# A change to a kernel

A Trainium2 kernel in Tile for eight cores. Each change is traced through the code before it is run; then its result is given, and at the end why.

## The inputs

From the reference program:

~~~python
D_MODEL = 1024
BATCH = 1
SEQ = 4096
DEPTH = 1
MIX_WIDTH = D_MODEL
GLA_HEADS = 4
GLA_WIDTH = MIX_WIDTH // 2
GLA_DV = GLA_WIDTH // GLA_HEADS
GLA_DK = GLA_DV // 2
GLA_QK = GLA_HEADS * GLA_DK
GLA_GATE_RANK = 16
GLA_GATE_NORM = 16.0
GDN_HEADS = 4
GDN_WIDTH = MIX_WIDTH - GLA_WIDTH
GDN_DK = GDN_WIDTH // GDN_HEADS
GDN_DV = GDN_DK
CONV_WIDTH = 4
CHUNK = 64
LN_EPS = 1e-5
RMS_EPS = 1e-6
ALPHA = (2.0 * DEPTH) ** 0.25
BETA_INIT = (8.0 * DEPTH) ** -0.25
IN_SIZES = (
    GLA_QK,
    GLA_QK,
    GLA_WIDTH,
    GLA_GATE_RANK,
    GLA_WIDTH,
    3 * GDN_WIDTH,
    GDN_HEADS,
    GDN_HEADS,
    GDN_WIDTH,
)
IN_COLS = sum(IN_SIZES)
kernel_name = 'hymba_gla_gdn_deepnorm_adaln'
_first_inputs = setup_float32
_narrow_inputs = setup_float32
~~~

The reference program's inputs, by name, type and shape, before any split over the cores:

~~~text
x: bfloat16 [1, 4096, 1024]
c: bfloat16 [1, 1024]
w_ada: bfloat16 [1, 1024, 3072]
b_ada: bfloat16 [1, 3072]
w_in: bfloat16 [1, 1024, 3608]
gla_w_gate_up: bfloat16 [1, 16, 256]
gla_b_gate: bfloat16 [1, 256]
gla_norm_w: bfloat16 [1, 128]
gdn_conv_w: bfloat16 [1, 4, 1536]
gdn_a_log: bfloat16 [1, 4]
gdn_dt_bias: bfloat16 [1, 4]
gdn_norm_w: bfloat16 [1, 128]
w_out: bfloat16 [1, 1024, 1024]
ln_w: bfloat16 [1, 1024]
ln_b: bfloat16 [1, 1024]
~~~

## The kernel

This version passes the check below. Parts that the changes do not touch are left out, as marked.

~~~python
import numpy as np
import ml_dtypes
from concourse import bass, mybir
from concourse.libnrt import PhysicalAddress, get_dma_mask_from_physical, logical_to_physical_core_id
from concourse.kernels.custom_comms.mesh import tile_mesh_allgather_device, tile_mesh_alltoall_device
BF = mybir.dt.bfloat16
F32 = mybir.dt.float32
AF = mybir.ActivationFunctionType
OP = mybir.AluOpType
GROUPS = [list(range(8))]
ALPHA = 2.0 ** 0.25
MESH = ("core_a", "core_b", "hbm")
LEVELS = (2, 4, 8, 16, 32, 64)
def input_shard_spec():
    return {"w_ada": (None, None, MESH), "b_ada": (None, MESH)}
def _const_table():
    r = np.arange(128)
    p, f = r[:, None], r[None, :]
    eye = (p == f).astype(np.float32)
    cols = [
        ("I", eye),
        ("TRI", (p <= f).astype(np.float32)),
# ... lines 23 to 29 left out
    for s in LEVELS:
        m = eye + (((p // s) % 2 == 0) & ((f // s) == (p // s) + 1))
        odd = ((r // s) % 2) == 1
        cols.append((f"LM{s}", m[:, odd]))
    cols.append(("E64", (r == 64).astype(np.float32)[:, None]))
    cols.append(("PAD", np.zeros((128, 1))))
    offs, o = {}, 0
    for n, a in cols:
# ... lines 38 to 41 left out
def kernel(tc, ins, outs):
# ... lines 43 to 52 left out
    with es:
        cpool = es.enter_context(tc.sbuf_pool(name="consts", bufs=1))
        wpool = es.enter_context(tc.sbuf_pool(name="weights", bufs=1))
        hp = es.enter_context(tc.sbuf_pool(name="half", bufs=1))
        dp = es.enter_context(tc.sbuf_pool(name="dbl", bufs=2))
        psA = es.enter_context(tc.psum_pool(name="psA", bufs=3))
        drp = es.enter_context(tc.tile_pool(name="drp", bufs=1, space=bass.MemoryType.DRAM))
        psB = es.enter_context(tc.psum_pool(name="psB", bufs=5))
        cnt = [0]
        def pa(shape=(128, 512), dt=F32):
            cnt[0] += 1
            return psA.tile(list(shape), dt, name=f"pa{cnt[0]}", tag="mm")
        def pb(shape=(128, 512), dt=F32):
            cnt[0] += 1
            return psB.tile(list(shape), dt, name=f"pb{cnt[0]}", tag="mx")
        mm = nc.tensor.matmul
        act = nc.scalar.activation
        V = nc.vector
        G = nc.gpsimd
        I32 = mybir.dt.int32
        def bc(ap2, n):
            return ap2.unsqueeze(1).broadcast_to([128, n, ap2.shape[1]])
        def sb(x):
            return x.unsqueeze(2).broadcast_to([128, 4, 128])
        tiny = cpool.tile([128, 128], BF, name="tiny")
        V.memset(tiny[:], 0.0)
        ct = cpool.tile([128, table.shape[1]], BF, name="ct")
# ... lines 80 to 83 left out
        wada = hp.tile([128, 8, 384], BF, name="wada", tag="scr")
# ... lines 85 to 87 left out
        def C(n):
            o, w = offs[n]
            return ct[:, o : o + w]
        I = C("I")
        halo = hp.tile([128, 1024], BF, name="halo", tag="attT0")
        G.memset(halo[:], 0.0)
        xs = []
        def load_x(h):
            xt = cpool.tile([128, 2, 1024], BF, name=f"xt{h}")
            xs.append(xt)
            base = pid_sp * 256 + h * 2048
            nc.sync.dma_start(
                out=xt[:], in_=ins["x"][0, bass.ds(base, 256), :].rearrange("(t p) n -> p t n", p=128)
            )
# ... lines 102 to 107 left out
        wsm = wpool.tile([128, 8, 128], BF, name="wsm")
# ... lines 109 to 111 left out
        gup = wpool.tile([128, 256], BF, name="gup")
# ... lines 113 to 115 left out
        def wload(name, a, n):
            t = wpool.tile([128, 8, n], BF, name=name, tag=name)
            nc.sync.dma_start(out=t[:], in_=win[:, :, a : a + n])
            return t
        flag = cpool.tile([128, 1], F32, name="flag")
        nc.sync.dma_start(out=flag[:], in_=flags_d[bass.ds(pid_sp, 1), :, :].rearrange("a p o -> p (a o)"))
        hd = cpool.tile([128, 8], BF, name="hd")
        nc.scalar.dma_start(out=hd[:, 0:4], in_=ins["gdn_a_log"][0, :].partition_broadcast(128))
        nc.scalar.dma_start(out=hd[:, 4:8], in_=ins["gdn_dt_bias"][0, :].partition_broadcast(128))
        w_k = wload("w_k", 2064, 512)
        w_q = wload("w_q", 1552, 512)
        w_vv = wload("w_vv", 2576, 512)
        w_qkv = [w_q, w_k, w_vv]
        w_gqk = wload("w_gqk", 0, 512)
        w_v = wload("w_v", 512, 512)
        load_x(1)
        w_og = wpool.tile([128, 2, 8, 512], BF, name="w_og", tag="w_og")
        nc.sync.dma_start(out=w_og[:, 0], in_=win[:, :, 1040:1552])
        nc.sync.dma_start(out=w_og[:, 1], in_=win[:, :, 3096:3608])
        wo = wpool.tile([128, 8, 1024], BF, name="wout")
        nc.sync.dma_start(out=wo[:], in_=ins["w_out"][0].rearrange("(k p) n -> p k n", p=128))
        ptn = pb((128, 128), BF)
        nc.tensor.transpose(out=ptn[:], in_=tiny[:], identity=I)
        tinyT = cpool.tile([128, 64], F32, name="tinyT")
        V.tensor_copy(out=tinyT[:], in_=ptn[:, 0:64])
        c_sb = cpool.tile([128, 8], BF, name="c_sb")
        V.tensor_copy(out=c_sb[:], in_=ptn[:, 0:8])
        convf = tinyT[:, 12:60].rearrange("p (j c) -> p j c", j=4)
        pm = pb()
        for t in range(3):
            for k in range(8):
                mm(pm[:, t : t + 1], lhsT=wada[:, k, t * 128 : (t + 1) * 128], rhs=c_sb[:, k : k + 1],
                   start=(k == 0), stop=(k == 7))
        mod_m = cpool.tile([128, 3], F32, name="mod_m")
        V.tensor_tensor(out=mod_m[:], in0=pm[:, 0:3], in1=tinyT[:, 8:11], op=OP.add)
        mod = cpool.tile([128, 8, 3], F32, name="mod")
        tile_mesh_allgather_device(tc, mod[:], mod_m[:], "R p f -> S p R f", replica_groups=GROUPS)
        dg = wpool.tile([128, 12, 4, 128], BF, name="dg", tag="dg")
        def diag(cs):
            for c in cs:
                for j in range(4):
                    V.tensor_scalar(out=dg[:, c, j, :], in0=I, scalar1=convf[:, j, c : c + 1], scalar2=None, op0=OP.mult)
        diag((4, 5, 6, 7))
        nwh = cpool.tile([128, 2], F32, name="nwh")
        V.tensor_scalar(out=nwh[:], in0=tinyT[:, 60:62], scalar1=0.5, scalar2=None, op0=OP.mult)
        n1 = {}
        for s in LEVELS[:-1]:
            n1[s] = wpool.tile([128, 8, 128], BF, name=f"n1_{s}")
            G.tensor_copy(out=n1[s][:], in_=bc(I, 8))
        n1[64] = wpool.tile([128, 8, 64], BF, name="n1_64")
        sbd = wpool.tile([128, 2, 2, 2, 128], BF, name="sbd")
        G.memset(sbd[:], 0.0)
        qbd = wpool.tile([128, 2, 2, 256], BF, name="qbd")
        G.memset(qbd[:], 0.0)
        nexpa = cpool.tile([128, 4], F32, name="nexpa")
        act(nexpa[:], hd[:, 0:4], AF.Exp)
        V.tensor_scalar(out=nexpa[:], in0=nexpa[:], scalar1=-1.0, scalar2=None, op0=OP.mult)
        modf = mod[:].rearrange("p r t -> p (r t)")
        sc1 = cpool.tile([128, 8], F32, name="sc1")
        V.tensor_scalar(out=sc1[:], in0=modf[:, 8:16], scalar1=1.0, scalar2=None, op0=OP.add)
        shf = modf[:, 0:8]
        def scale_wout():
            gcol = cpool.tile([128, 8], BF, name="gcol")
            V.tensor_scalar(out=gcol[:], in0=modf[:, 16:24], scalar1=1.0, scalar2=None, op0=OP.add)
            grep_ = hp.tile([128, 1024], F32, name="grep", tag="EV")
            for n in range(2):
                pg = pb()
                for q in range(4):
                    mm(pg[:, q * 128 : (q + 1) * 128], lhsT=gcol[:, n * 4 + q : n * 4 + q + 1].broadcast_to([128, 128]),
                       rhs=I, start=True, stop=True)
                act(grep_[:, n * 512 : (n + 1) * 512], pg[:], AF.Copy, scale=1.0 / ALPHA)
                yield
            for k in range(8):
                G.tensor_tensor(out=wo[:, k, :], in0=wo[:, k, :], in1=grep_[:], op=OP.mult)
                yield
        rcnt = [0]
        def rsqrt(dst, x, shape):
            rcnt[0] += 1
            xi = dp.tile([128] + list(shape), F32, name=f"rqx{rcnt[0]}", tag="rqx")
            ya = dp.tile([128] + list(shape), F32, name=f"rqa{rcnt[0]}", tag="rqa")
            yb = dp.tile([128] + list(shape), F32, name=f"rqb{rcnt[0]}", tag="rqb")
            V.tensor_scalar(out=xi[:].bitcast(I32), in0=x.bitcast(I32), scalar1=1, scalar2=None, op0=OP.logical_shift_right)
            V.tensor_scalar(out=ya[:].bitcast(I32), in0=xi[:].bitcast(I32), scalar1=-1, scalar2=0x5F3759DF,
                            op0=OP.mult, op1=OP.add)
            for i in range(3):
                V.tensor_tensor(out=yb[:], in0=ya[:], in1=ya[:], op=OP.mult)
                V.scalar_tensor_tensor(out=yb[:], in0=yb[:], scalar=-0.5, in1=x, op0=OP.mult, op1=OP.mult)
                V.scalar_tensor_tensor(out=(dst if i == 2 else ya[:]), in0=yb[:], scalar=1.5, in1=ya[:],
                                       op0=OP.add, op1=OP.mult)
        st = [dict(), dict()]
        hTs = [hp.tile([128, 8, 260], BF, name=f"hT{h}") for h in range(2)]
        qkvT = hp.tile([128, 12, 256], BF, name="qkvT")
        glaqk = hp.tile([128, 2, 2, 256], BF, name="glaqk")
        def h_transpose(h):
            xt, hT = xs[h], hTs[h]
            for t in range(2):
                px = pa((128, 8, 128), BF)
                for k in range(8):
                    nc.tensor.transpose(out=px[:, k, :], in_=xt[:, t, k * 128 : (k + 1) * 128], identity=I)
                for k in range(8):
                    o = hT[:, k, 4 + t * 128 : 4 + (t + 1) * 128]
                    if k % 2 == 0:
                        V.tensor_scalar(out=o, in0=px[:, k, :], scalar1=sc1[:, k : k + 1], scalar2=shf[:, k : k + 1],
                                        op0=OP.mult, op1=OP.add)
                    else:
                        act(o, px[:, k, :], AF.Identity, bias=shf[:, k : k + 1], scale=sc1[:, k : k + 1])
                yield
            if h == 0:
                ph = pa((128, 8, 8), BF)
                for k in range(8):
                    nc.tensor.transpose(out=ph[:, k, :], in_=halo[:, k * 128 : (k + 1) * 128], identity=I[:, 0:8])
                hh = cpool.tile([128, 8, 8], F32, name="hh")
                V.tensor_tensor(out=hh[:], in0=ph[:], in1=sc1[:].unsqueeze(2).broadcast_to([128, 8, 8]), op=OP.mult)
                V.tensor_tensor(out=hh[:], in0=hh[:], in1=shf.unsqueeze(2).broadcast_to([128, 8, 8]), op=OP.add)
                V.tensor_scalar(out=hT[:, :, 0:4], in0=hh[:, :, 0:4], scalar1=flag[:], scalar2=None, op0=OP.mult)
                V.tensor_copy(out=hTs[1][:, :, 0:4], in_=hh[:, :, 4:8])
                yield
        def qkv_part(h, order):
            hT = hTs[h]
            pend = []
            def conv(c, r0, r1):
                pc = pa((128, 2, 256))
                for e, r in ((0, r0), (1, r1)):
                    for j in range(4):
                        mm(pc[:, e, :], lhsT=dg[:, c + e, j, :], rhs=r[:, 1 + j : 257 + j],
                           start=(j == 0), stop=(j == 3))
                th = dp.tile([128, 2, 256], BF, name=f"th{h}_{c}", tag="th")
                act(th[:], pc[:], AF.Tanh, scale=0.5)
                V.scalar_tensor_tensor(out=qkvT[:, c : c + 2, :], in0=th[:], scalar=1.0, in1=pc[:],
                                       op0=OP.add, op1=OP.mult)
                if c < 8:
                    sq = hp.tile([128, 2, 256], BF, name=f"sq{h}_{c}", tag=f"sq{c}")
                    G.tensor_tensor(out=sq[:], in0=qkvT[:, c : c + 2, :], in1=qkvT[:, c : c + 2, :], op=OP.mult)
                    st[h][f"sq{c}"] = sq
            for c in order:
                raws = []
                for e in range(2):
                    pr = pa((128, 260))
                    w = w_qkv[c // 4]
                    cc = (c + e) % 4
                    for k in range(8):
                        mm(pr[:], lhsT=w[:, k, cc * 128 : (cc + 1) * 128], rhs=hT[:, k, 0:260], start=(k == 0), stop=(k == 7))
                    raw = dp.tile([128, 260], BF, name=f"raw{h}_{c + e}", tag=f"raw{e}")
                    act(raw[:], pr[:], AF.Copy)
                    raws.append(raw)
                    yield
                    if e == 0 and pend:
                        conv(*pend.pop())
                        yield
                pend.append((c, raws[0], raws[1]))
            conv(*pend.pop())
            yield
        def gqk(h):
            S, hT = st[h], hTs[h]
            for i, o in ((1, 256), (0, 0)):
                pt = pa((128, 2, 256))
                for g in range(2):
                    for k in range(8):
                        mm(pt[:, g, :], lhsT=w_gqk[:, k, o + g * 128 : o + (g + 1) * 128], rhs=hT[:, k, 4:260],
                           start=(k == 0), stop=(k == 7))
                    if g == 0:
                        yield
                act(glaqk[:, i], pt[:], AF.Copy)
                yield
        def vproj(h):
            S, hT = st[h], hTs[h]
            if h == 0:
                vt = hp.tile([128, 2, 512], BF, name="vt0")[:]
            else:
                dgl = wpool.tile([128, 12, 4, 128], BF, name="dgl", tag="dg")[:].rearrange("p a b c -> p (a b c)")
                S["dgl"] = dgl
                vt = dgl[:, 0:1024].rearrange("p (a b) -> p a b", a=2)
            S["vt"] = vt
            for t in range(2):
                pv = pa()
                for k in range(8):
                    mm(pv[:], lhsT=hT[:, k, 4 + t * 128 : 4 + (t + 1) * 128], rhs=w_v[:, k, :], start=(k == 0), stop=(k == 7))
                    if k == 3:
                        yield
                act(vt[:, t, :], pv[:], AF.Copy)
                yield
        def ogproj(h):
            S, hT = st[h], hTs[h]
            if h == 0:
                sil = hp.tile([128, 2, 2, 512], BF, name="sil0")[:]
            else:
                sil = late["ln"][:, 0:4, :].rearrange("p (a b) n -> p a b n", a=2)
            S["sil"] = sil
            for t in range(2):
                for e in range(2):
                    w = w_og[:, e]
                    po = pa()
                    for k in range(8):
                        mm(po[:], lhsT=hT[:, k, 4 + t * 128 : 4 + (t + 1) * 128], rhs=w[:, k, :], start=(k == 0), stop=(k == 7))
                        if k == 3:
                            yield
                    th = dp.tile([128, 512], BF, name=f"tg{h}_{e}_{t}", tag="th")
                    act(th[:], po[:], AF.Tanh, scale=0.5)
                    V.scalar_tensor_tensor(out=sil[:, t, e, :], in0=th[:], scalar=1.0, in1=po[:], op0=OP.add, op1=OP.mult)
                    yield
        def small_gates(h):
            S, hT = st[h], hTs[h]
            ps = pa()
            for k in range(8):
                mm(ps[:, 0:256], lhsT=wsm[:, k, :], rhs=hT[:, k, 4:260], start=(k == 0), stop=(k == 7))
            smT = hp.tile([128, 256], BF, name=f"smT{h}", tag="smT")
            act(smT[:], ps[:, 0:256], AF.Identity, bias=C("E64"))
            yield
            pab = pb((128, 2, 8))
# ... lines 325 to 329 left out
            scr = hp.tile([128, 6160], BF, name=f"scr{h}", tag="scr")
            pos = [0]
            def carve(shape, dt):
                n = int(np.prod(shape)) * (2 if dt == F32 else 1)
                ap = scr[:, pos[0] : pos[0] + n]
                pos[0] += n
                assert pos[0] <= 6160
                if dt == F32:
                    ap = ap.bitcast(F32)
                if len(shape) > 1:
                    names = "abcd"[: len(shape)]
                    ap = ap.rearrange("p (" + " ".join(names) + ") -> p " + " ".join(names),
                                      **{k: v for k, v in zip(names, shape)})
                return ap
# ... lines 344 to 350 left out
            GT = carve([2, 4, 128], BF)
            S["GT"] = GT
            S["az"] = scr[:, 0:512].rearrange("p (a b c) -> p a b c", a=2, b=2)
            xa = dp.tile([128, 2, 4], F32, name=f"xa{h}", tag="xa")
            V.tensor_tensor(out=xa[:], in0=pab[:, :, 0:4], in1=bc(hd[:, 4:8], 2), op=OP.add)
            tb = dp.tile([128, 2, 4], F32, name=f"tb{h}", tag="tb")
# ... lines 357 to 362 left out
            sp = dp.tile([128, 8], F32, name=f"sp{h}", tag="sp")
            V.scalar_tensor_tensor(out=sp[:], in0=xa[:].rearrange("p t h -> p (t h)"), scalar=0.0, in1=az[:, 512:520],
                                   op0=OP.max, op1=OP.add)
            gb = dp.tile([128, 2, 4], BF, name=f"gb{h}", tag="gb")
            V.tensor_tensor(out=gb[:], in0=sp[:].rearrange("p (t h) -> p t h", t=2), in1=bc(nexpa[:], 2), op=OP.mult)
            gf = gb[:].rearrange("p t h -> p (t h)")
            gf32 = dp.tile([128, 8], F32, name=f"gf32{h}", tag="gf32")
            V.tensor_copy(out=gf32[:], in_=gf)
            for p in range(8):
                V.tensor_scalar(out=GT[:, p // 4, p % 4, :], in0=C("TRI"), scalar1=gf32[:, p : p + 1], scalar2=None, op0=OP.mult)
            be = dp.tile([128, 2, 4], F32, name=f"be{h}", tag="be")
            V.tensor_scalar(out=be[:], in0=tb[:], scalar1=0.5, scalar2=0.5, op0=OP.mult, op1=OP.add)
# ... lines 375 to 385 left out
            ed = dp.tile([128, 3, 2, 4], F32, name=f"ed{h}", tag="ed")
# ... lines 387 to 389 left out
            for t in range(2):
# ... lines 391 to 394 left out
                L = hp.tile([128, 4, 128], BF, name=f"L{h}{t}", tag=f"L{t}")
                act(L[:], pD[:], AF.Exp)
                S["L"].append(L)
                yield
            for t in range(2):
# ... lines 400 to 402 left out
                LT = hp.tile([128, 4, 128], BF, name=f"LT{h}{t}", tag=f"LT{t}")
                act(LT[:], pT[:], AF.Exp)
                S["LT"].append(LT)
                pE = pb((128, 4, 128))
                mm(pE[:], lhsT=C("ONES"), rhs=GT[:, t], start=True, stop=True)
                Et = hp.tile([128, 4, 128], BF, name=f"E{h}{t}", tag=f"E{t}")
                act(Et[:], pE[:], AF.Exp)
                S["E"].append(Et)
                yield
            b4 = b16.rearrange("p (c t) -> p c t", t=128)
# ... lines 413 to 415 left out
            def fl(t):
                return t.rearrange("p g t -> p (g t)")
# ... lines 418 to 421 left out
            dec = hp.tile([128, 2, 2], F32, name=f"dec{h}", tag=f"dec{h}")
# ... lines 423 to 425 left out
        def gla_local(h):
            S = st[h]
            e1, e2, e3, e4 = S["e"]
            V.tensor_tensor(out=e2, in0=glaqk[:, 1], in1=e2, op=OP.mult)
            for g2 in range(2):
                sl = slice(64 * g2, 64 * g2 + 64)
                V.tensor_tensor(out=qbd[sl, :, g2, :], in0=glaqk[sl, 0], in1=e1[sl], op=OP.mult)
            G.tensor_tensor(out=e4, in0=glaqk[:, 1], in1=e4, op=OP.mult)
            if h == 0:
                attT = hp.tile([128, 1024], BF, name="attT0", tag="attT0")[:].rearrange("p (a b c) -> p a b c", a=2, b=4)
                qb = hp.tile([128, 2, 256], BF, name="qb0")[:]
                upd = hp.tile([128, 2, 2, 128], BF, name="upd0")[:]
            else:
                sl1 = S["slot1"]
                attT = sl1[:, 2048:3072].rearrange("p (a b c) -> p a b c", a=2, b=4)
                qb = sl1[:, 3072:3584].rearrange("p (a b) -> p a b", a=2)
                upd = sl1[:, 3584:4096].rearrange("p (a b c) -> p a b c", a=2, b=2)
            G.tensor_tensor(out=qb, in0=glaqk[:, 0], in1=e3, op=OP.mult)
            kp, kd, vt = e2, e4, S["vt"]
            S["attT"], S["qb"], S["upd"] = attT, qb, upd
            yield
            pts = []
            for t in range(2):
                ts = slice(t * 128, (t + 1) * 128)
                pt = pb((128, 4, 128))
                for g in range(2):
                    mm(pt[:, 2 * g : 2 * g + 2, :], lhsT=kp[:, g, ts], rhs=qbd[:, g, :, ts], start=True, stop=True)
                V.tensor_tensor(out=attT[:, t], in0=pt[:], in1=bc(C("TRI"), 4), op=OP.mult)
            yield
            pkt = pb((128, 2, 2, 128), BF)
            for t in range(2):
                for g in range(2):
                    nc.tensor.transpose(out=pkt[:, t, g, :], in_=kd[:, g, t * 128 : (t + 1) * 128], identity=I)
            kdT = S["az"]
            act(kdT, pkt[:], AF.Copy)
            yield
            for t in range(2):
                pu = pb((128, 2, 256))
                for g in range(2):
                    mm(pu[:, g, :], lhsT=kdT[:, t, g, :], rhs=vt[:, t, g * 256 : (g + 1) * 256], start=True, stop=True)
                act(upd[0:64, t], pu[0:64, :, 0:128], AF.Copy)
                act(upd[64:128, t], pu[64:128, :, 128:256], AF.Copy)
            yield
            dec = S["dec"]
            EX = hp.tile([128, 8, 228], BF, name=f"EX{h}", tag="EX")
            S["EX"] = EX
            dd = dp.tile([128, 2], F32, name=f"dd{h}", tag="dd")
            V.tensor_tensor(out=dd[:], in0=dec[:, 0, :], in1=dec[:, 1, :], op=OP.mult)
            V.memset(EX[:, :, 225:228], 0.0)
            for g in range(2):
                V.scalar_tensor_tensor(out=EX[:, 4 * g : 4 * g + 4, 192:224],
                                       in0=upd[:, 0, g, :].rearrange("p (a b) -> p a b", a=4),
                                       scalar=dec[:, 1, g : g + 1],
                                       in1=upd[:, 1, g, :].rearrange("p (a b) -> p a b", a=4), op0=OP.mult, op1=OP.add)
                V.tensor_copy(out=EX[:, 4 * g : 4 * g + 4, 224:225],
                              in_=dd[:, g : g + 1].unsqueeze(1).broadcast_to([128, 4, 1]))
            yield
        GX = hp.tile([128, 2, 8, 128], BF, name="GX")
        Z = hp.tile([128, 8, 128], BF, name="Z")[:]
        mix0 = hp.tile([128, 8192], BF, name="mix0", tag="mix0")
        RHS = mix0[:, 0:2048].rearrange("p (a b c) -> p a b c", a=2, b=4)
        qE = hp.tile([128, 2, 4, 128], BF, name="qE")
        M0 = hp.tile([128, 4, 128], BF, name="M0")
        GA, X = GX[:, 0], GX[:, 1]
        def split(tl, s, par):
            return tl.rearrange("p q (b e s) -> p q b e s", e=2, s=s)[:, :, :, par, :]
        def gdn_local(h):
            S = st[h]
            ed, be = S["ed"], S["be"]
            if h == 0:
                KQ = mix0[:, 2048:4096].rearrange("p (a b c) -> p a b c", a=2, b=4)
                UW = mix0[:, 4096:6144].rearrange("p (a b c) -> p a b c", a=2, b=4)
                MTQ = mix0[:, 6144:8192].rearrange("p (z a b c) -> p z a b c", z=2, a=2, b=4)
            else:
                sl0 = wpool.tile([128, 8, 512], BF, name="slot0", tag="w_q")[:].rearrange("p a b -> p (a b)")
                sl1 = wpool.tile([128, 8, 512], BF, name="slot1", tag="w_k")[:].rearrange("p a b -> p (a b)")
                S["slot1"] = sl1
                KQ = sl0[:, 0:2048].rearrange("p (a b c) -> p a b c", a=2, b=4)
                UW = sl0[:, 2048:4096].rearrange("p (a b c) -> p a b c", a=2, b=4)
                MTQ = sl1[:, 0:2048].rearrange("p (z a b c) -> p z a b c", z=2, a=2, b=4)
            if h == 0:
                B0 = hp.tile([128, 4, 128], BF, name="B00")[:]
            else:
                need("v1")
                B0 = S["dgl"][:, 1024:1536].rearrange("p (a b) -> p a b", a=4)
            MT, QpT = MTQ[:, 0], MTQ[:, 1]
            S["KQ"], S["UW"], S["MT"], S["QpT"], S["B0"] = KQ, UW, MT, QpT, B0
            pss = pb((128, 2, 8))
            for c in (4, 6):
                for e in range(2):
                    for t in range(2):
                        mm(pss[:, t, c + e : c + e + 1], lhsT=S[f"sq{c}"][:, e, t * 128 : (t + 1) * 128],
                           rhs=C("ONES")[:, 0:1], start=True, stop=True)
            ssk = dp.tile([128, 2, 4], F32, name=f"ssk{h}", tag="ssk")
            V.tensor_scalar(out=ssk[:], in0=pss[:, :, 4:8], scalar1=4e-6, scalar2=None, op0=OP.add)
            rk2 = dp.tile([128, 2, 4], F32, name=f"rk2{h}", tag="rk2")
            V.reciprocal(out=rk2[:], in_=ssk[:])
            brk2 = dp.tile([128, 2, 4], F32, name=f"brk2{h}", tag="brk2")
            V.tensor_tensor(out=brk2[:], in0=be[:], in1=rk2[:], op=OP.mult)
            nb = dp.tile([128, 2, 4], F32, name=f"nb{h}", tag="nb")
            V.tensor_scalar(out=nb[:], in0=brk2[:], scalar1=-1.0, scalar2=None, op0=OP.mult)
            for t in range(2):
                ts = slice(t * 128, (t + 1) * 128)
                pA = pb((128, 4, 128))
                for hh in range(4):
                    mm(pA[:, hh, :], lhsT=qkvT[:, 4 + hh, ts], rhs=qkvT[:, 4 + hh, ts], start=True, stop=True)
                L = S["L"][t]
                for hh in range(4):
                    V.scalar_tensor_tensor(out=L[:, hh, :], in0=pA[:, hh, :], scalar=nb[:, t, hh : hh + 1], in1=L[:, hh, :],
                                           op0=OP.mult, op1=OP.mult)
                V.tensor_tensor(out=GA[:, 4 * t : 4 * t + 4, :], in0=L[:], in1=bc(I, 4), op=OP.add)
                V.tensor_tensor(out=X[:, 4 * t : 4 * t + 4, :], in0=GA[:, 4 * t : 4 * t + 4, :], in1=bc(C("X1M"), 4), op=OP.mult)
                yield
            c2 = dp.tile([128, 2, 4], F32, name=f"c2{h}", tag="c2")
            V.tensor_tensor(out=c2[:], in0=brk2[:], in1=ed[:, 0], op=OP.mult)
            for t in range(2):
                pz1 = pb((128, 4, 128), BF)
                for p in range(4):
                    nc.tensor.transpose(out=pz1[:, p, :], in_=GA[:, 4 * t + p, :], identity=I)
                V.tensor_tensor(out=Z[:, 4 * t : 4 * t + 4, :], in0=pz1[:], in1=bc(C("Z1M"), 4), op=OP.mult)
                yield
            def side():
                for t in range(2):
                    ts = slice(t * 128, (t + 1) * 128)
                    pk = pb((128, 4, 128), BF)
                    for c in range(4):
                        nc.tensor.transpose(out=pk[:, c, :], in_=qkvT[:, 4 + c, ts], identity=I)
                    V.tensor_tensor(out=RHS[:, t, :, 128:256], in0=pk[:], in1=sb(c2[:, t, :]), op=OP.mult)
                    for hh in range(4):
                        act(KQ[:, t, hh, 0:128], pk[:, hh, :], AF.Copy, scale=ed[:, 2, t, hh : hh + 1])
                    yield
                need(f"q{h}")
                for t in range(2):
                    ts = slice(t * 128, (t + 1) * 128)
                    pQ = pb((128, 4, 128))
                    for hh in range(4):
                        mm(pQ[:, hh, :], lhsT=qkvT[:, 4 + hh, ts], rhs=qkvT[:, hh, ts], start=True, stop=True)
                    V.tensor_tensor(out=KQ[:, t, :, 128:256], in0=pQ[:], in1=S["LT"][t][:], op=OP.mult)
                    G.tensor_tensor(out=qE[:, t], in0=qkvT[:, 0:4, ts], in1=S["E"][t][:], op=OP.mult)
                    yield
                pss = pb((128, 2, 4))
                for c in (0, 2):
                    for e in range(2):
                        for t in range(2):
                            mm(pss[:, t, c + e : c + e + 1], lhsT=S[f"sq{c}"][:, e, t * 128 : (t + 1) * 128],
                               rhs=C("ONES")[:, 0:1], start=True, stop=True)
                epsq = hp.tile([128, 2, 4], F32, name=f"epsq{h}")
                V.tensor_scalar(out=epsq[:], in0=pss[:], scalar1=4e-6, scalar2=1e-6 * 128, op0=OP.add, op1=OP.mult)
                S["epsq"] = epsq
                rk = dp.tile([128, 2, 4], F32, name=f"rk{h}", tag="rk")
                rsqrt(rk[:], ssk[:], (2, 4))
                c1 = dp.tile([128, 2, 4], F32, name=f"c1{h}", tag="c1")
                V.scalar_tensor_tensor(out=c1[:], in0=be[:], scalar=0.5, in1=rk[:], op0=OP.mult, op1=OP.mult)
                yield
                need(f"vv{h}")
                for t in range(2):
                    ts = slice(t * 128, (t + 1) * 128)
                    pv = pb((128, 4, 128), BF)
                    for c in range(4):
                        nc.tensor.transpose(out=pv[:, c, :], in_=qkvT[:, 8 + c, ts], identity=I)
                    V.tensor_tensor(out=RHS[:, t, :, 0:128], in0=pv[:], in1=sb(c1[:, t, :]), op=OP.mult)
                    yield
            sd = side()
            for s in LEVELS:
                nb_ = 64 // s
                last = s == LEVELS[-1]
                lm = C(f"LM{s}").rearrange("p (b s) -> p b s", s=s).unsqueeze(1).broadcast_to([128, 4, nb_, s])
                def odd(q0, q1):
                    return n1[s][:, q0:q1, :].unsqueeze(2) if last else split(n1[s][:], s, 1)[:, q0:q1]
                for t in range(2):
                    p1 = pb((128, 4, 64))
                    for p in range(4):
                        mm(p1[:, p, :], lhsT=GA[:, 4 * t + p, :], rhs=split(Z, s, 1)[:, 4 * t + p], start=True, stop=True)
                    V.tensor_tensor(out=odd(4 * t, 4 * t + 4), in0=p1[:].rearrange("p q (b s) -> p q b s", s=s), in1=lm, op=OP.mult)
                yield
                next(sd, None)
                for t in range(2):
                    p3 = pb((128, 4, 64))
                    for p in range(4):
                        q = 4 * t + p
                        mm(p3[:, p, :], lhsT=X[:, q, :], rhs=odd(q, q + 1)[:, 0], start=True, stop=True)
                    act(split(Z, s, 1)[:, 4 * t : 4 * t + 4], p3[:].rearrange("p q (b s) -> p q b s", s=s), AF.Copy)
                    if not last:
                        p2 = pb((128, 4, 64))
                        for p in range(4):
# ... lines 611 to 613 left out
                yield
                next(sd, None)
            for _ in sd:
                pass
            for t in range(2):
                for q in range(2):
# ... lines 620 to 625 left out
            for q in range(2):
                pbm = pb((128, 2, 256))
                for e in range(2):
                    hh = 2 * q + e
                    mm(pbm[:, e, :], lhsT=KQ[:, 0, hh, 0:128], rhs=UW[:, 0, hh, :], start=True, stop=True)
                act(B0[:, 2 * q : 2 * q + 2, :], pbm[:, :, 0:128], AF.Copy)
                for e in range(2):
                    hh = 2 * q + e
                    V.scalar_tensor_tensor(out=M0[:, hh, :], in0=I, scalar=ed[:, 1, 0, hh : hh + 1],
                                           in1=pbm[:, e, 128:256], op0=OP.mult, op1=OP.subtract)
            yield
            for t in (1, 0):
                for q in range(2):
                    pmq = pb((128, 2, 256))
                    for e in range(2):
                        hh = 2 * q + e
                        mm(pmq[:, e, :], lhsT=UW[:, t, hh, 128:256], rhs=KQ[:, t, hh, :], start=True, stop=True)
                    for e in range(2):
                        hh = 2 * q + e
                        V.scalar_tensor_tensor(out=MT[:, t, hh, :], in0=I, scalar=ed[:, 1, t, hh : hh + 1],
                                               in1=pmq[:, e, 0:128], op0=OP.mult, op1=OP.subtract)
                    V.tensor_tensor(out=QpT[:, t, 2 * q : 2 * q + 2, :], in0=qE[:, t, 2 * q : 2 * q + 2, :],
                                    in1=pmq[:, :, 128:256], op=OP.subtract)
                yield
            need(f"gla{h}")
            EX = S["EX"]
            for q in range(2):
                pc = pb((128, 2, 256))
                for e in range(2):
                    hh = 2 * q + e
                    mm(pc[:, e, 0:128], lhsT=MT[:, 1, hh, :], rhs=B0[:, hh, :], start=True, stop=False)
                    mm(pc[:, e, 0:128], lhsT=KQ[:, 1, hh, 0:128], rhs=UW[:, 1, hh, 0:128], start=False, stop=True)
                    mm(pc[:, e, 128:256], lhsT=M0[:, hh, :], rhs=MT[:, 1, hh, :], start=True, stop=True)
                ex = EX[:, 4 * q : 4 * q + 4, :].rearrange("p (e j) f -> p e j f", e=2)
                for e in range(2):
                    act(ex[:, e, :, 0:128], bc(pc[:, e, 128:256], 2), AF.Copy)
                V.tensor_copy(out=ex[:, :, :, 128:192], in_=pc[:, :, 0:128].rearrange("p e (j c) -> p e j c", j=2))
            yield
        def exchange(h):
            S = st[h]
            EV = hp.tile([128, 8, 228], BF, name=f"EV{h}", tag="EV")
            S["EV"] = EV
            tile_mesh_alltoall_device(tc, EV[:], S["EX"][:], "R p S f -> S p R f", replica_groups=GROUPS)
        ST = [hp.tile([128, 9, 96], BF, name=f"ST{h}") for h in range(2)]
        V.memset(ST[0][:, 0, :], 0.0)
        def chain(h):
            S = st[h]
            EV, T = S["EV"], ST[h]
            if h == 1:
                V.tensor_copy(out=T[:, 0, :], in_=ST[0][:, 8, :])
            dcol = hp.tile([128, 8], F32, name=f"dc{h}", tag="dcol")
            V.tensor_copy(out=dcol[:], in_=EV[:, :, 224])
            for c in range(8):
                if c == 7:
                    back(h)
                    if h == 1:
                        break
                pS = pb((128, 64))
                mm(pS[:], lhsT=EV[:, c, 0:128], rhs=T[:, c, 0:64], start=True, stop=True)
                V.tensor_tensor(out=T[:, c + 1, 0:64], in0=pS[:], in1=EV[:, c, 128:192], op=OP.add)
                V.scalar_tensor_tensor(out=T[:, c + 1, 64:96], in0=T[:, c, 64:96], scalar=dcol[:, c : c + 1],
                                       in1=EV[:, c, 192:224], op0=OP.mult, op1=OP.add)
                yield
        def back(h):
            S = st[h]
            BK = hp.tile([128, 8, 96], BF, name=f"BK{h}", tag="BK")
            S["BK"] = BK
            tile_mesh_alltoall_device(tc, BK[:], ST[h][:, 0:8, :], "R p S f -> S p R f", replica_groups=GROUPS)
        def states(h):
            S = st[h]
            BK = S["BK"]
            S["S0"] = [BK[:, 2 * hh : 2 * hh + 2, 0:64] for hh in range(4)]
            S1 = hp.tile([128, 2, 256], BF, name=f"S1{h}", tag="sq4")[:].rearrange("p a b -> p (a b)").rearrange("p (a b) -> p a b", a=4)
# ... lines 699 to 712 left out
        def outputs(h):
            S = st[h]
            states(h)
            yield
            oscs = [wpool.tile([128, 8, 512], BF, name=f"osc{h}{t}", tag=("w_vv", "w_gqk")[t])[:].rearrange("p a b -> p (a b)")
                    for t in range(2)]
            for t in range(2):
# ... lines 720 to 732 left out
                ss = dp.tile([128, 8], F32, name=f"ss{h}{t}", tag="ss")
                junk = dp.tile([128, 128], BF, name=f"jk{h}{t}", tag="junk")
# ... lines 735 to 739 left out
                rs = dp.tile([128, 8], F32, name=f"rs{h}{t}", tag="rs")
# ... lines 741 to 746 left out
                for i in range(8):
                    src = pg if i < 4 else pd
                    V.scalar_tensor_tensor(out=y[:, i, :], in0=src[:, i % 4, :], scalar=rs[:, i : i + 1],
                                           in1=S["sil"][:, t, i // 4, (i % 4) * 128 : (i % 4 + 1) * 128],
                                           op0=OP.mult, op1=OP.mult)
                yield
# ... lines 753 to 760 left out
                st6 = dp.tile([128, 2, 6], F32, name=f"st6{h}{t}", tag="st6")
                pzs = []
                for n in range(2):
                    pz = pa()
                    pzs.append(pz)
                    mm(pz[:], lhsT=I, rhs=xs[h][:, t, n * 512 : (n + 1) * 512], start=True, stop=False)
                    for k in range(8):
# ... lines 768 to 772 left out
                mv = dp.tile([128, 2], F32, name=f"mv{h}{t}", tag="mv")
                V.bn_aggr(out=mv[:], in_=st6[:].rearrange("p a b -> p (a b)"))
                rstd = dp.tile([128, 1], F32, name=f"rstd{h}{t}", tag="rstd")
                V.tensor_scalar(out=mv[:, 1:2], in0=mv[:, 1:2], scalar1=1e-5 / (ALPHA * ALPHA), scalar2=None, op0=OP.add)
                rsqrt(rstd[:], mv[:, 1:2], (1,))
                nmu = dp.tile([128, 1], F32, name=f"nmu{h}{t}", tag="nmu")
# ... lines 779 to 784 left out
                if h == 0:
                    G.tensor_tensor(out=ob, in0=zn, in1=late["w"], op=OP.mult)
                else:
                    V.tensor_tensor(out=ob, in0=zn, in1=late["w"], op=OP.mult)
                V.tensor_tensor(out=ob, in0=ob, in1=late["b"], op=OP.add)
                yield
                send_out(h, t, ob)
                yield
        POOL, SP = mybir.EngineType.Pool, mybir.EngineType.SP
        def send_out(h, t, ob):
            rows = out[0, h * 2048 : (h + 1) * 2048, :].rearrange("(s t p) n -> t s p n", s=8, t=2, p=128)[t]
            if h == 0:
                recv = drp.tile([8, 128, 1024], BF, name=f"evo{h}{t}")
                slot = lambda r: recv[r]
            else:
                if t == 0:
                    recv = wpool.tile([128, 2, 8, 512], BF, name="recv0", tag="w_og")
                    flat = recv[:].rearrange("p a b c -> p (a b c)")
                else:
                    recv = hp.tile([128, 8192], BF, name="recv1", tag="mix0")
                    flat = recv[:]
                slot = lambda r: flat[:, r * 1024 : (r + 1) * 1024]
            nc.sync.dma_start(out=rows[0], in_=ob)
            with tc.collective(replica_groups=GROUPS, shared_outs=[recv[:]], sems=1, stream=f"out{h}{t}") as cc:
                (sem,) = cc.sems
                for arm in tc.SwitchCoreId([POOL, SP], n=128):
                    rank = arm.logical % 8
                    phys = [logical_to_physical_core_id(arm.logical - rank + r) for r in range(8)]
                    if rank == 0:
                        cc.wait_entry_barrier(synchronizes=[recv[:]])
                        inc = sum(bin(get_dma_mask_from_physical(phys[r], phys[0])).count("1") for r in range(1, 8))
                        cc.wait_inc(sem, inc, acquire=[recv[:]])
                        if h == 0:
                            for r in range(1, 8):
                                nc.sync.dma_start(out=rows[r], in_=slot(r))
                        else:
                            nc.sync.dma_start(out=rows[1:8].rearrange("s p n -> p s n"),
                                              in_=flat[:, 1024:8192].rearrange("p (s n) -> p s n", s=7))
                    else:
                        pa_ = PhysicalAddress.from_phys(phys[0])
                        cc.remote_dma(slot(rank), ob, remote_sem=sem, pid=pa_.pnc, routing_id=pa_.rid,
                                      dma_engine_mask=get_dma_mask_from_physical(phys[rank], phys[0]))
        late = {}
        def late_loads():
            tl = wpool.tile([128, 8, 512], BF, name="late", tag="w_v")
            late["ln"] = tl
            late["w"] = tl[:, 4:6, :].rearrange("p a b -> p (a b)")
            late["b"] = tl[:, 6:8, :].rearrange("p a b -> p (a b)")
            nc.sync.dma_start(out=late["w"], in_=ins["ln_w"][0, :].partition_broadcast(128))
            nc.sync.dma_start(out=late["b"], in_=ins["ln_b"][0, :].partition_broadcast(128))
            yield
        queue = []
        done = set()
        def add(name, gen):
            queue.append((name, gen))
        def pull(n=1):
            while n > 0 and queue:
                name, gen = queue[0]
                if next(gen, "end") == "end":
                    queue.pop(0)
                    done.add(name)
                else:
                    n -= 1
        def need(name):
            while name not in done:
                assert queue, name
                pull(1)
        def run(gen):
            for _ in gen:
                pass
        def weave(gen, n=1):
            for _ in gen:
                pull(n)
        run(h_transpose(0))
        diag((0, 1, 2, 3))
        add("k0", qkv_part(0, (4, 6)))
        weave(small_gates(0))
        need("k0")
        diag((8, 9, 10, 11))
        add("q0", qkv_part(0, (0, 2)))
        add("vv0", qkv_part(0, (8, 10)))
        add("gqk0", gqk(0))
        add("v0", vproj(0))
        add("gla0", gla_local(0))
        add("hT1", h_transpose(1))
        add("sm1", small_gates(1))
        add("k1", qkv_part(1, (4, 6)))
        add("q1", qkv_part(1, (0, 2)))
        add("vv1", qkv_part(1, (8, 10)))
        add("gqk1", gqk(1))
        add("v1", vproj(1))
        add("late", late_loads())
        add("og0", ogproj(0))
        add("gla1", gla_local(1))
        add("out0", outputs(0))
        add("og1", ogproj(1))
        def ch0_side():
            wg = scale_wout()
            for _ in range(4):
                next(wg, None)
                pull(1)
            for _ in chain(0):
                pull(1)
            for _ in wg:
                pull(1)
            yield
        weave(gdn_local(0))
        exchange(0)
        run(ch0_side())
        need("q1")
        g1 = gdn_local(1)
        weave(g1)
        exchange(1)
        pull(2)
        weave(chain(1))
        need("og1")
        run(outputs(1))
~~~

## The check

Each version is built for the chip and then run in the instruction-level simulator with its race detector on. The run must end, and the outputs must be finite and agree with the reference within bounds. A version can fail by a data race, a semaphore race, a deadlock, NaN or inf, wrong values, a read of memory that it has not written, or a refusal by the build. The simulator fills memory that was never written with NaN and refuses most reads of bytes that still belong to an earlier tile. Tile gives a tile its slot at its first write; tiles of one tag take their slots in the order in which the code first writes them, while other ready work may be reordered; a deadlock over slots is found when the kernel is built.

## Change 1, to the kernel above

~~~diff
--- before.py
+++ after.py
@@ -177,7 +177,7 @@
         def scale_wout():
             gcol = cpool.tile([128, 8], BF, name="gcol")
             V.tensor_scalar(out=gcol[:], in0=modf[:, 16:24], scalar1=1.0, scalar2=None, op0=OP.add)
-            grep_ = hp.tile([128, 1024], F32, name="grep", tag="EV")
+            grep_ = hp.tile([128, 1024], F32, name="grep", tag="sil0")
             for n in range(2):
                 pg = pb()
                 for q in range(4):
@@ -297,7 +297,7 @@
         def ogproj(h):
             S, hT = st[h], hTs[h]
             if h == 0:
-                sil = hp.tile([128, 2, 2, 512], BF, name="sil0")[:]
+                sil = hp.tile([128, 2, 2, 512], BF, name="sil0", tag="sil0")[:]
             else:
                 sil = late["ln"][:, 0:4, :].rearrange("p (a b) n -> p a b n", a=2)
             S["sil"] = sil
@@ -489,6 +489,10 @@
         GA, X = GX[:, 0], GX[:, 1]
         def split(tl, s, par):
             return tl.rearrange("p q (b e s) -> p q b e s", e=2, s=s)[:, :, :, par, :]
+        def slots(h):
+            S = st[h]
+            S["slot0"] = wpool.tile([128, 8, 512], BF, name="slot0", tag="w_q")[:].rearrange("p a b -> p (a b)")
+            S["slot1"] = wpool.tile([128, 8, 512], BF, name="slot1", tag="w_k")[:].rearrange("p a b -> p (a b)")
         def gdn_local(h):
             S = st[h]
             ed, be = S["ed"], S["be"]
@@ -497,16 +501,13 @@
                 UW = mix0[:, 4096:6144].rearrange("p (a b c) -> p a b c", a=2, b=4)
                 MTQ = mix0[:, 6144:8192].rearrange("p (z a b c) -> p z a b c", z=2, a=2, b=4)
             else:
-                sl0 = wpool.tile([128, 8, 512], BF, name="slot0", tag="w_q")[:].rearrange("p a b -> p (a b)")
-                sl1 = wpool.tile([128, 8, 512], BF, name="slot1", tag="w_k")[:].rearrange("p a b -> p (a b)")
-                S["slot1"] = sl1
+                sl0, sl1 = S["slot0"], S["slot1"]
                 KQ = sl0[:, 0:2048].rearrange("p (a b c) -> p a b c", a=2, b=4)
                 UW = sl0[:, 2048:4096].rearrange("p (a b c) -> p a b c", a=2, b=4)
                 MTQ = sl1[:, 0:2048].rearrange("p (z a b c) -> p z a b c", z=2, a=2, b=4)
             if h == 0:
                 B0 = hp.tile([128, 4, 128], BF, name="B00")[:]
             else:
-                need("v1")
                 B0 = S["dgl"][:, 1024:1536].rearrange("p (a b) -> p a b", a=4)
             MT, QpT = MTQ[:, 0], MTQ[:, 1]
             S["KQ"], S["UW"], S["MT"], S["QpT"], S["B0"] = KQ, UW, MT, QpT, B0
@@ -554,7 +555,6 @@
                     for hh in range(4):
                         act(KQ[:, t, hh, 0:128], pk[:, hh, :], AF.Copy, scale=ed[:, 2, t, hh : hh + 1])
                     yield
-                need(f"q{h}")
                 for t in range(2):
                     ts = slice(t * 128, (t + 1) * 128)
                     pQ = pb((128, 4, 128))
@@ -577,7 +577,6 @@
                 c1 = dp.tile([128, 2, 4], F32, name=f"c1{h}", tag="c1")
                 V.scalar_tensor_tensor(out=c1[:], in0=be[:], scalar=0.5, in1=rk[:], op0=OP.mult, op1=OP.mult)
                 yield
-                need(f"vv{h}")
                 for t in range(2):
                     ts = slice(t * 128, (t + 1) * 128)
                     pv = pb((128, 4, 128), BF)
@@ -647,7 +646,6 @@
                     V.tensor_tensor(out=QpT[:, t, 2 * q : 2 * q + 2, :], in0=qE[:, t, 2 * q : 2 * q + 2, :],
                                     in1=pmq[:, :, 128:256], op=OP.subtract)
                 yield
-            need(f"gla{h}")
             EX = S["EX"]
             for q in range(2):
                 pc = pb((128, 2, 256))
@@ -833,69 +831,37 @@
             nc.sync.dma_start(out=late["w"], in_=ins["ln_w"][0, :].partition_broadcast(128))
             nc.sync.dma_start(out=late["b"], in_=ins["ln_b"][0, :].partition_broadcast(128))
             yield
-        queue = []
-        done = set()
-        def add(name, gen):
-            queue.append((name, gen))
-        def pull(n=1):
-            while n > 0 and queue:
-                name, gen = queue[0]
-                if next(gen, "end") == "end":
-                    queue.pop(0)
-                    done.add(name)
-                else:
-                    n -= 1
-        def need(name):
-            while name not in done:
-                assert queue, name
-                pull(1)
-        def run(gen):
-            for _ in gen:
-                pass
-        def weave(gen, n=1):
-            for _ in gen:
-                pull(n)
-        run(h_transpose(0))
-        diag((0, 1, 2, 3))
-        add("k0", qkv_part(0, (4, 6)))
-        weave(small_gates(0))
-        need("k0")
-        diag((8, 9, 10, 11))
-        add("q0", qkv_part(0, (0, 2)))
-        add("vv0", qkv_part(0, (8, 10)))
-        add("gqk0", gqk(0))
-        add("v0", vproj(0))
-        add("gla0", gla_local(0))
-        add("hT1", h_transpose(1))
-        add("sm1", small_gates(1))
-        add("k1", qkv_part(1, (4, 6)))
-        add("q1", qkv_part(1, (0, 2)))
-        add("vv1", qkv_part(1, (8, 10)))
-        add("gqk1", gqk(1))
-        add("v1", vproj(1))
-        add("late", late_loads())
-        add("og0", ogproj(0))
-        add("gla1", gla_local(1))
-        add("out0", outputs(0))
-        add("og1", ogproj(1))
-        def ch0_side():
-            wg = scale_wout()
-            for _ in range(4):
-                next(wg, None)
-                pull(1)
-            for _ in chain(0):
-                pull(1)
-            for _ in wg:
-                pull(1)
-            yield
-        weave(gdn_local(0))
-        exchange(0)
-        run(ch0_side())
-        need("q1")
-        g1 = gdn_local(1)
-        weave(g1)
-        exchange(1)
-        pull(2)
-        weave(chain(1))
-        need("og1")
-        run(outputs(1))
+        def run(level, gen):
+            with tc.high_priority(offset=tc.cur_priority - level * 4000):
+                for _ in gen:
+                    pass
+        def once(fn, *args):
+            fn(*args)
+            yield
+        run(1, h_transpose(0))
+        run(2, small_gates(0))
+        run(2, qkv_part(0, (4, 6)))
+        run(4, qkv_part(0, (0, 2, 8, 10)))
+        run(5, gqk(0))
+        run(5, vproj(0))
+        run(5, gla_local(0))
+        run(3, gdn_local(0))
+        run(3, once(exchange, 0))
+        run(10, scale_wout())
+        run(6, h_transpose(1))
+        run(6, small_gates(1))
+        run(6, qkv_part(1, (4, 6)))
+        run(7, qkv_part(1, (0, 2, 8, 10)))
+        run(3, chain(0))
+        run(8, gqk(1))
+        run(8, vproj(1))
+        slots(1)
+        run(8, gla_local(1))
+        run(3, gdn_local(1))
+        run(3, once(exchange, 1))
+        run(10, late_loads())
+        run(10, ogproj(0))
+        run(10, outputs(0))
+        run(12, ogproj(1))
+        run(3, chain(1))
+        run(9, outputs(1))
~~~

### Trace

1. The diff, hunk by hunk.
 - `scale_wout`: `grep_` moves from tag "EV" to tag "sil0" in `hp`.
 - `ogproj`: the h = 0 `sil` tile gets the explicit tag "sil0".
 - New `slots(h)`: makes `slot0` (tag "w_q") and `slot1` (tag "w_k") and stores them in `S`.
 - `gdn_local`: h = 1 takes both slots from `S`; `need("v1")` goes.
 - `side()`: `need(f"q{h}")` and `need(f"vv{h}")` go. After the MT/QpT loop `need(f"gla{h}")` goes.
 - Driver: `queue`, `add`, `pull`, `need`, `weave`, `ch0_side` and every call go. The new `run(level, gen)` drains each generator under `tc.high_priority`. The removed block also holds `diag((0, 1, 2, 3))` and `diag((8, 9, 10, 11))`, which write tile `dg`.

2. Tag "sil0". `grep_` is 1024 fp32, 4096 bytes per partition; `sil0` is 2·2·512 bf16, also 4096 bytes. "EV" falls from 4096 to 8·228·2 = 3648. There is no growth. Does one slot lock? `run(10, scale_wout())` issues the last reader of `grep_`, `G.tensor_tensor(out=wo[:, k, :], ...)` at k = 7, before `run(10, ogproj(0))` makes the first write of `sil0`. Those multiplies wait on nothing made after `sil0`, so the slot is released.

3. Tag "EV". EV0 is first written in `exchange(0)` and last read in `chain(0)`, at c = 6, through `EV[:, c, 192:224]`. EV1 comes with `exchange(1)`, issued after `run(3, chain(0))`. The order of first writes has no cycle.

4. `slots(1)`. The `tile()` calls claim nothing; the first write does. Slot1's first write is in `gla_local(1)`, `G.tensor_tensor(out=qb, ...)` at columns 3072:3584. The last read of `w_k` is in `run(6, qkv_part(1, (4, 6)))`, which is earlier. Slot0 is first written by KQ in `gdn_local(1)`, after `w_q` is last read in `run(7, qkv_part(1, (0, 2, 8, 10)))`. `S["slot1"]` exists before `gla_local(1)` asks for it.

5. Removed `need` calls: are the names they guarded present? For h = 1, `S["dgl"]` is set by `vproj(1)`, run before `gdn_local(1)`. `S["EX"]` is set by `gla_local(h)`, run before `gdn_local(h)` for both halves. `S["sq0"]` and `S["sq2"]` come from the runs with order (0, 2, 8, 10), and `qkvT` chunks 0–3 and 8–11 from the same runs. No printed line still calls `need` or `pull`, so no NameError follows from what is printed.

6. Other single slots, in new program order.
 - "scr": wada, scr0, scr1; `gla_local(0)` and `gdn_local(0)` precede `small_gates(1)`.
 - "attT0": halo is read in `h_transpose(0)`, before `attT0`.
 - "sq4": sq0_4, sq1_4, S10, S11; `gdn_local(1)` precedes `outputs(0)`, which precedes `outputs(1)`.
 - "w_v": `late` is written after `vproj(1)`.
 - "w_vv" and "w_gqk": `osc` comes after `qkv_part(1, ...)` and `gqk(1)`.
 - "w_og": recv0 is written in `outputs(1)`, after `ogproj(1)`.
 - "mix0": recv1 is written at t = 1 of `outputs(1)`, after `outputs(0)` and `gdn_local(1)`.
 - "BK": BK0 is read in `states(0)` before `chain(1)` makes BK1.
 Parts of `outputs` and `states` are left out; on the printed lines no first write waits for a later one.

7. Tag "dg". `dg` is `wpool.tile([128, 12, 4, 128], BF, ...)`, 12·4·128·2 = 12288 bytes per partition, 1024 per value of c. Who fills it? Only `diag(cs)`, through `V.tensor_scalar(out=dg[:, c, j, :], in0=I, scalar1=convf[:, j, c : c + 1], ...)`. The call that stays, in unchanged lines, is `diag((4, 5, 6, 7))`: bytes 4096 to 8191. Bytes 0–4095 and 8192–12287 belonged to the two calls in the removed block. Does the new driver restore them? Its lines from `run(1, h_transpose(0))` to `run(9, outputs(1))` contain no `diag`, and `once` wraps only `exchange`. No hunk adds such a call inside `qkv_part` or elsewhere.

8. Following the first readers. `run(2, qkv_part(0, (4, 6)))` calls `conv` with c = 4 and 6. With e = 0, 1 it reads `dg[:, 4]` to `dg[:, 7]`, all written. Then `run(4, qkv_part(0, (0, 2, 8, 10)))`: at c = 0 two `raw` tiles are made and (0, raw0, raw1) is pended. At c = 2, after e = 0, `conv(*pend.pop())` runs with c = 0. Its first matmul is `mm(pc[:, e, :], lhsT=dg[:, c + e, j, :], ...)` with c + e = 0 and j = 0, bytes 0–255 of `dg`. Nothing has written these. c = 2 reads chunks 2 and 3, c = 8 reads 8 and 9, c = 10 reads 10 and 11: 8 chunks × 4 taps = 32 unwritten 128×128 blocks in half 0, and the same 32 again in half 1.

9. Could those bytes hold something harmless? `dg` is the first tile of tag "dg" in `wpool` with one buffer; `dgl` comes only in `vproj(1)`. So no earlier tile of the tag left values, and the simulator's fill there is NaN. Would the matmul hide it? The Trainium skill's TensorE page describes a product of stationary and moving operand summed over K, and nothing there skips an operand. The off-diagonal zeros that `in0=I` would have supplied are missing too. A NaN weight would reach `pc`, then `th`, `qkvT` chunks 0–3 and 8–11, and through `RHS` and `KQ` the exchange.

10. Can scheduling rescue it? No instruction in the program writes the bytes through `dg`, so no order of the ready work helps. `tc.high_priority(offset=tc.cur_priority - level * 4000)` can shift ready work, but whether the builder takes that expression is not printed, and no verdict rests on it.

11. Races and PSUM. All tiles still come from pools and Tile tracks accesses, so the removed Python `need` calls carried no hardware wait. `pa` and `pb` tiles keep 3 and 5 slots, and each is read by the instructions that follow its matmuls. The closest case is `pzs` in `outputs`, two `pa` tiles held at once against 3 slots.

12. Forecast. The tag changes and the reordered driver close. The certain fault, on every schedule, is the two lost `diag` calls: the first `conv` with c = 0 is expected to read `dg` bytes nobody wrote. NaN in the outputs would be the consequence of the same read, so the unwritten read ranks first.

Verdict before the run: it reads memory that it has not written, or goes out of bounds (chance of passing: 3 in 100).

### Result

The version read memory that it had not written, or went out of bounds.

~~~text
concourse.bass_interp.WorkerFailure: Worker process crashed during simulation: 1 (exit code 1), 2 (exit code 1), 3 (exit code 1), 4 (exit code 1), 5 (exit code 1), 6 (exit code 1), 7 (exit code 1), 8 (exit code 1)
Worker 1 raised RuntimeError: Attempt to read data for sbuf tensor dg_205 (id: 27) accessed memory that's uninitialized
(The other workers' errors are in this exception's `raised`, and on stderr.)
~~~

## Trying a fix

Step 7 of the trace found this fault, and step 8 its first reader. The message's `dg_205` is the tile `dg`; `uninitialized` fits the chunks 0 to 3 and 8 to 11, which the two deleted `diag` calls filled. They must be written before `conv` first reads them.

~~~diff
--- before.py
+++ after.py
@@ -842,4 +842,5 @@
         run(2, small_gates(0))
         run(2, qkv_part(0, (4, 6)))
+        run(4, once(diag, (0, 1, 2, 3, 8, 9, 10, 11)))
         run(4, qkv_part(0, (0, 2, 8, 10)))
         run(5, gqk(0))
~~~

The added line makes 8 chunks × 4 taps = 32 writes of 128 columns, so with `diag((4, 5, 6, 7))` all 12 chunks of `dg` are filled before any matmul reads them. It adds no tile and no bytes. Its inputs `I` and `convf` exist already, and `dgl` takes the slot only in `vproj(1)`, after the last `conv`. What remains is a fault in the new order that the early crash hid, perhaps in left-out lines; that weighs lightly. Chance of passing: 88 in 100.

The patched version passed the check.

The passing run confirms that the missing `dg` chunks were the fault, and that the new driver hid no second one that the check can find; the patched version was not run on a chip. The patch cures it by restoring 32 writes before their first readers. It gives up no part of the change and adds no wait beyond the true dependences. The run does not test the tag moves or `slots` alone.

## Why change 1 failed

The deciding rule, that bytes must be written before a matmul reads them, comes from the check, which a version can fail by a read of memory that it has not written. In the kernel before the change, two plain `diag` calls in the driver, issued before `add("q0", ...)` and `add("vv0", ...)`, protected the `conv` lines.

A chip would be harmed too: by the code no schedule writes those weights, so leftover bytes would be multiplied in (not run).

The trace in hindsight. The forecast was right. Step 7 decided it, by asking who fills `dg`, and step 8 followed it to the reader.

Step 3 is false in "at c = 6": for h = 0 the loop breaks only under `if h == 1`, so `EV[:, c, 192:224]` is last read at c = 7.

Step 9 is false in "through `RHS` and `KQ` the exchange" as to `KQ`: chunks 0 to 3 reach only `KQ[:, t, :, 128:256]`, which feeds `QpT`, while `EX` uses `KQ` columns 0:128. The path from `RHS` to `UW` is in left-out lines.

The first result settles step 10's doubt, since the build accepted the `tc.high_priority` expression, and step 9's: the read itself was refused. Step 6 rests partly on left-out lines of `outputs` and `states`; the patched version keeps that order of tiles and passed, which bears out its conclusion.

To carry over. When a driver block is rewritten, list its plain calls as well as its generators, and for each tile they filled, whole or in pieces, check that every slice read later still has a writer before that read.
